# A change to a kernel

A Trainium2 kernel in Tile. Each change is traced through the code before it is run; then its result is given, and at the end why.

## The inputs

From the reference program:

~~~python
D_MODEL = 2048
BATCH = 1
SEQ = 512
DEPTH = 1
GRID_W = 64
CTX_LEN = 256
D_MIX = D_MODEL
D_ATTN = D_MIX // 2
D_RWKV = D_MIX - D_ATTN
HEAD_DIM = 64
N_HEADS_A = D_ATTN // HEAD_DIM
N_KV_HEADS = 4
GQA_GROUP = N_HEADS_A // N_KV_HEADS
WINDOW = 128
BLOCK = 128
BAND = BLOCK + 2 * WINDOW
ROPE_BASE = 10000.0
RWKV_HEAD = 64
N_HEADS_R = D_RWKV // RWKV_HEAD
D_DECAY_LORA = max(32, int(round(1.8 * D_RWKV ** 0.5 / 32)) * 32)
D_AAA_LORA = max(32, int(round(1.8 * D_RWKV ** 0.5 / 32)) * 32)
D_GATE_LORA = max(32, int(round(0.6 * D_RWKV ** 0.8 / 32)) * 32)
D_FF = -(-(8 * D_MODEL) // (3 * 256)) * 256
NORM_EPS = 1e-6
LNX_EPS = 64e-5
MASK_VALUE = -1e30
ATTN_SPLITS = (D_ATTN, N_KV_HEADS * HEAD_DIM, N_KV_HEADS * HEAD_DIM)
RWKV_SPLITS = (D_RWKV, D_RWKV, D_RWKV, D_DECAY_LORA, D_DECAY_LORA, D_AAA_LORA, D_AAA_LORA, D_GATE_LORA)
D_IN_ATTN = sum(ATTN_SPLITS)
D_IN_RWKV = sum(RWKV_SPLITS)
D_IN = D_IN_ATTN + D_IN_RWKV
F32 = jnp.float32
def setup_inputs(seed: int = 0) -> dict:
    key = jax.random.key(seed)
    ks = jax.random.split(key, 27)
    nrm = lambda k, shape, s: jax.random.normal(k, shape, jnp.float32) * s
    uni = lambda k, shape, lo, hi: jax.random.uniform(k, shape, jnp.float32, lo, hi)
    L = DEPTH
    return {
        'x': nrm(ks[0], (BATCH, SEQ, D_MODEL), 1.0),
        'c': nrm(ks[1], (BATCH, D_MODEL), 1.0),
        'ctx': nrm(ks[2], (BATCH, CTX_LEN, D_MODEL), 1.0),
        'c_ctx': nrm(ks[3], (D_MODEL,), 1.0),
        'ada_w': nrm(ks[4], (L, D_MODEL, 6 * D_MODEL), 0.5 * D_MODEL ** -0.5),
        'ada_b': nrm(ks[5], (L, 6 * D_MODEL), 0.02),
        'norm1_g': 1.0 + nrm(ks[6], (L, D_MODEL), 0.05),
        'norm2_g': 1.0 + nrm(ks[7], (L, D_MODEL), 0.05),
        'w_in': nrm(ks[8], (L, D_MODEL, D_IN), D_MODEL ** -0.5),
        'attn_sink': nrm(ks[9], (L, N_HEADS_A), 0.5),
        'ts_prev': uni(ks[10], (L, D_IN_RWKV), 0.0, 0.5),
        'ts_next': uni(ks[11], (L, D_IN_RWKV), 0.0, 0.5),
        'w0': uni(ks[12], (L, 2, D_RWKV), -4.0, 1.0),
        'w_up': nrm(ks[13], (L, 2, D_DECAY_LORA, D_RWKV), 0.1),
        'a0': nrm(ks[14], (L, 2, D_RWKV), 0.5),
        'a_up': nrm(ks[15], (L, 2, D_AAA_LORA, D_RWKV), 0.1),
        'k_k': 0.85 + nrm(ks[16], (L, D_RWKV), 0.05),
        'k_a': 1.0 + nrm(ks[17], (L, D_RWKV), 0.05),
        'r_k': nrm(ks[18], (L, D_RWKV), 0.1),
        'g_up': nrm(ks[19], (L, D_GATE_LORA, D_RWKV), D_GATE_LORA ** -0.5),
        'lnx_g': 1.0 + nrm(ks[20], (L, D_RWKV), 0.05),
        'lnx_b': nrm(ks[21], (L, D_RWKV), 0.02),
        'w_out': nrm(ks[22], (L, D_MIX, D_MODEL), D_MIX ** -0.5),
        'ffn_w1': nrm(ks[23], (L, D_MODEL, D_FF), D_MODEL ** -0.5),
        'ffn_w3': nrm(ks[24], (L, D_MODEL, D_FF), D_MODEL ** -0.5),
        'ffn_w2': nrm(ks[25], (L, D_FF, D_MODEL), D_FF ** -0.5),
        'final_norm_g': 1.0 + nrm(ks[26], (D_MODEL,), 0.05),
    }
def setup_inputs(seed=0):
    import zlib
    import numpy as np
    out = dict(_drawn_inputs(seed))
    spreads = {}
    factors = {'ada_b': 2.687,
     'norm1_g': 4.976,
     'norm2_g': 15.475,
     'attn_sink': 8.0,
     'w_up': 3.761,
     'k_k': 200.0,
     'k_a': 5.019,
     'lnx_g': 64.0,
     'lnx_b': 200.0}
    for name, (base, spread) in spreads.items():
        noise = np.random.default_rng([zlib.crc32(name.encode()), seed]).standard_normal(out[name].shape)
        drawn = base * np.exp(spread * noise) if base else spread * noise
        out[name] = jnp.asarray(drawn.astype(out[name].dtype))
    for name, factor in factors.items():
        out[name] = (out[name] * factor).astype(out[name].dtype)
    return out
~~~

## The kernel

This version passes the check below. Parts that the changes do not touch are left out, as marked.

~~~python
import math
from contextlib import ExitStack
import numpy as np
import concourse.bass as bass
import concourse.tile as tile
from concourse import bass_utils, mybir
from concourse._compat import with_exitstack
F32 = mybir.dt.float32
F32R = mybir.dt.float32r
F16 = mybir.dt.float16
BF16 = mybir.dt.bfloat16
AF = mybir.ActivationFunctionType
ALU = mybir.AluOpType
PSUM = bass.MemoryType.PSUM
DRAM = bass.MemoryType.DRAM
P = 128
D = 2048
KT = D // P
T = 512
C = 256
TA = C + T
NC_ = TA // 64
NCC = C // 64
DFF = 5632
NFF = DFF // P
FCH = 4
FPC = NFF // FCH
KAPPA = math.exp(-0.5)
C0 = 32.0
LOG_A, LOG_D = 0, 1
T_K0, T_V, T_Q, T_LORA, T_GATE, T_PAIR = 0, 2, 4, 12, 14, 16
PC = {}
_o = 0
for _n, _w in (("n1g", 16), ("n2g", 16), ("fng", 16), ("adab", 96), ("mup", 28), ("mun", 28), ("w0", 16), ("a0", 16),
               ("kk", 8), ("ka", 8), ("rk", 8), ("lng", 8), ("lnb", 8), ("sink", 16), ("c", 32)):
    PC[_n] = (_o, _w)
    _o += _w
NPC = _o
LEVELS = (1, 2, 4, 8, 16, 32)
NB = 4
POOL_LEVELS = (3, 4)
@with_exitstack
def hybrid_layer_kernel(ctx: ExitStack, tc: tile.TileContext, xT, ctxT, pcol, ada_w, w_in, lora_up, w_out, w13, w2,
                        c_f32, c_rwkv, c_rope, c_mask, out, dbg=None):
    nc = tc.nc
    dbg = dbg or {}
    const = ctx.enter_context(tc.tile_pool(name="const", bufs=1))
    dram = ctx.enter_context(tc.tile_pool(name="dram", bufs=1, space=DRAM))
    ps_mm = ctx.enter_context(tc.tile_pool(name="ps_mm", bufs=2, space=PSUM))
    par = const.tile([P, NPC], F32, name="par")
    nc.sync.dma_start(par, pcol)
    cf = const.tile([P, 5 * P + 64], F32, name="cf")
    nc.sync.dma_start(cf, c_f32)
    ident, ones, bones, center, bmean = (cf[:, i * P:(i + 1) * P] for i in range(5))
    istack = cf[:, 5 * P:5 * P + 64]
    def pc(name, i=0, n=1):
        o = PC[name][0]
        return par[:, o + i:o + i + n]
    modT = const.tile([P, 96, 2], F32, name="modT")
    cst = const.tile([P, 8], F32, name="cst")
    for i, v in enumerate((1e-6, 64e-5, -KAPPA * C0, KAPPA * C0, 0.0)):
        nc.vector.memset(cst[:, i:i + 1], v)
    EPS, LNEPS, NKC, PKC, ZERO = (cst[:, i:i + 1] for i in range(5))
    wp = None
    def split_weight(src, n):
        raw = wp.tile([P, 1024], F32, tag="raw", name="raw", bufs=3)
        hi = wp.tile([P, 1024], F32R, tag="whi", name="whi")
        lo = wp.tile([P, 1024], F32R, tag="wlo", name="wlo")
        nc.sync.dma_start(raw[:, :n], src)
        with tc.high_priority():
            nc.scalar.activation(hi[:, :n], raw[:, :n], AF.Copy)
            nc.vector.tensor_tensor(lo[:, :n], raw[:, :n], hi[:, :n].bitcast(F32), op=ALU.subtract)
        return hi, lo
    def mm3(ps, whi, wlo, hhi, hlo, first, last):
        nc.tensor.matmul(ps, lhsT=whi, rhs=hhi, start=first, stop=False)
        nc.tensor.matmul(ps, lhsT=whi, rhs=hlo, start=False, stop=False)
        nc.tensor.matmul(ps, lhsT=wlo, rhs=hhi, start=False, stop=last)
    def rsqrt_newton(pool, x, n, lnscale, lnbias, tag):
        v = pool.tile([P, n], F32, tag=tag + "v", name="rs_v", bufs=1)
        nc.scalar.activation(v, x, AF.Identity, bias=lnbias, scale=lnscale)
        l = pool.tile([P, n], F32, tag=tag + "l", name="rs_l", bufs=1)
        nc.scalar.activation(l, v, AF.Ln)
        y = pool.tile([P, n], F32, tag=tag + "y", name="rs_y", bufs=1)
        nc.scalar.activation(y, l, AF.Exp, scale=-0.5)
        nc.scalar.activation(l, y, AF.Square)
        nc.vector.scalar_tensor_tensor(v, v, -0.5, l, op0=ALU.mult, op1=ALU.mult)
        nc.vector.scalar_tensor_tensor(y, v, 1.5, y, op0=ALU.add, op1=ALU.mult)
        return y
    def ada_group(pool, psp, pstag, siluT, sel, j, nbuf=2):
        ps = psp.tile([P, 512], F32, tag=pstag, name="ps_ada")
        for q in range(4):
            a = pool.tile([P, 4, 512], F32, tag="ada", name="ada", bufs=nbuf)
            nc.sync.dma_start(a, ada_w[j, q])
            for i in range(4):
                nc.tensor.matmul(ps[32 * i:32 * i + 32, :], lhsT=siluT[:, 4 * q + i, :], rhs=a[:, i, :],
                                 start=(q == 0), stop=(q == 3))
        ad = pool.tile([P, 512], F32, tag="adas", name="adas", bufs=1)
        nc.scalar.activation(ad, ps, AF.Copy)
        pt = psp.tile([P, 512], F32, tag=pstag, name="ps_adat")
        for i in range(4):
            nc.tensor.matmul(pt[:, 2 * i:2 * i + 2], lhsT=ad[:, i * P:(i + 1) * P], rhs=sel, start=True, stop=True)
        nc.vector.tensor_tensor(modT[:, 4 * j:4 * j + 4, :], pt[:, 0:8].rearrange("p (a b) -> p a b", b=2),
                                pc("adab", 4 * j, 4).unsqueeze(2).broadcast_to([P, 4, 2]), op=ALU.add)
    mixd = dram.tile([KT, P, T], F32, name="mixd")
    NP_ = 8
    ltd = [[dram.tile([P, NC_, 192], F32, name=f"ltd{p}_{d}") for d in range(2)] for p in range(NP_)]
    bkd = [[dram.tile([P, NC_, P], F32, name=f"bkd{p}_{d}") for d in range(2)] for p in range(NP_)]
    vtd = [dram.tile([2, 64, NC_, 64], F32, name=f"vtd{p}") for p in range(NP_)]
    bvd = [dram.tile([P, T], F32, name=f"bvd{p}") for p in range(NP_)]
    p1d = [dram.tile([KT, P, T], F32, name=f"p1d{f}") for f in range(2)]
    gtd = [dram.tile([P, T], F32, name=f"gtd{p}") for p in range(NP_)]
    siluT = const.tile([P, KT, 32], F32, name="siluT")
    gall = const.tile([P, 16, NC_], F32, name="gall")
    sel = const.tile([P, 2], F32, name="sel")
    with ExitStack() as hs:
        hp = hs.enter_context(tc.tile_pool(name="hp", bufs=1))
        hhi = hp.tile([P, KT, T], F32R, name="hhi")
        hlo = hp.tile([P, KT, T], F32R, name="hlo")
        chi = hp.tile([P, KT, C], F32R, name="chi")
        clo = hp.tile([P, KT, C], F32R, name="clo")
        with tc.tile_pool(name="st", bufs=2) as st, tc.tile_pool(name="ps_st", bufs=2, space=PSUM) as ps_st:
            nc.vector.memset(siluT, 0.0)
            cc = pc("c", 0, 32)
            th = st.tile([P, 32], F32, name="th", bufs=1)
            nc.scalar.activation(th, cc, AF.Tanh, scale=0.5)
            nc.vector.tensor_scalar(th, th, 0.5, 0.5, op0=ALU.mult, op1=ALU.add)
            nc.vector.tensor_tensor(siluT[:, :, 0:2], th.rearrange("p (k v) -> p k v", v=2),
                                    cc.rearrange("p (k v) -> p k v", v=2), op=ALU.mult)
            nc.vector.tensor_reduce(sel[:, 0:1], ident[:, 0:128:32], axis=mybir.AxisListType.X, op=ALU.add)
            nc.vector.tensor_reduce(sel[:, 1:2], ident[:, 1:128:32], axis=mybir.AxisListType.X, op=ALU.add)
            xs = st.tile([P, KT, T], F32, name="xs", bufs=1)
            cs = st.tile([P, KT, C], F32, name="cs", bufs=1)
# ... lines 133 to 140 left out
            for src, n in ((xs, T), (cs, C)):
                pss = ps_mm.tile([P, 512], F32, tag="mm", name="ps_ss")
                for k in range(KT):
                    sq = st.tile([P, T], F32, tag="sq", name="sq")
# ... lines 145 to 150 left out
            gsc = const.tile([P, KT, 2], F32, name="gsc")
# ... lines 152 to 154 left out
            for k in range(KT):
                for src, hi, lo, n, v in ((xs, hhi, hlo, T, 0), (cs, chi, clo, C, 1)):
                    sc, sh = gsc[:, k, v:v + 1], modT[:, k, v:v + 1]
                    nc.scalar.activation(hi[:, k, :], src[:, k, :], AF.Identity, bias=sh, scale=sc)
                    h32 = st.tile([P, T], F32, tag="h32", name="h32")
# ... lines 160 to 164 left out
        wp = hs.enter_context(tc.tile_pool(name="wp", bufs=2))
        def z_tile(j, with_ctx):
            ps = ps_mm.tile([P, 512], F32, tag="mm", name="ps_z")
# ... lines 168 to 174 left out
            if with_ctx:
                psc = ps_mm.tile([P, 512], F32, tag="mm", name="ps_zc")
# ... lines 177 to 182 left out
        with tc.tile_pool(name="at", bufs=2) as at, tc.tile_pool(name="ps_at", bufs=2, space=PSUM) as ps_at:
            rope = at.tile([P, 2, T], F32, name="rope", bufs=1)
            nc.sync.dma_start(rope, c_rope)
            mf = at.tile([P, 2 * P], F32, tag="rsh", name="mf")
            nc.sync.dma_start(mf, c_mask)
            mbf = at.tile([P, 2 * P], BF16, name="mbf", bufs=1)
            nc.vector.tensor_copy(mbf, mf)
            id_bf = at.tile([P, P], BF16, name="id_bf", bufs=1)
            nc.vector.tensor_copy(id_bf, ident)
            shuf = [(i + 16) % 32 for i in range(32)]
            def rotate(ps, dst):
                sh = at.tile([P, T], F32, tag="rsh", name="rsh")
                nc.vector.stream_shuffle(sh, ps, shuf)
                nc.vector.tensor_tensor(dst, ps, rope[:, 0, :], op=ALU.mult)
                nc.vector.tensor_tensor(sh, sh, rope[:, 1, :], op=ALU.mult)
                nc.vector.tensor_tensor(dst, dst, sh, op=ALU.add)
            kT = [at.tile([P, TA], F32, name=f"kT{g}", bufs=1) for g in range(2)]
# ... lines 200 to 203 left out
            vt = at.tile([P, 6, 256], F32, name="vt", bufs=1)
            psv = [ps_at.tile([P, 2, 512], F32, tag="s", name="ps_v") for _ in range(2)]
            psv = [t_[:, u, 0:256] for t_ in psv for u in range(2)]
            psv += [ps_at.tile([P, 512], F32, tag="pt", name="ps_v2")[:, 0:256] for _ in range(2)]
# ... lines 208 to 223 left out
            def q_tiles(g):
                for i in range(4):
                    ps, _ = z_tile(T_Q + 4 * g + i, False)
                    qT[g, i] = at.tile([P, T], F32, tag=f"q{i}", name=f"q{g}{i}")
                    rotate(ps, qT[g, i])
            def attention(g):
                for b in range(4):
# ... lines 231 to 234 left out
                    PT = [at.tile([P, 5, 4, P], F32, tag=f"PT{e}", name=f"PT{e}", bufs=1) for e in range(2)]
                    for i in range(4):
                        s = [ps_at.tile([P, 2, 512], F32, tag="s", name="ps_s") for _ in range(2)]
# ... lines 238 to 267 left out
                        mx = at.tile([P, 2], F32, tag="mx", name="mx")
                        den = at.tile([P, 2], F32, tag="den", name="den")
                        es = at.tile([P, 2], F32, tag="es", name="es")
                        pr = at.tile([P, 2, 5 * P], F32, tag="pr", name="pr")
# ... lines 272 to 291 left out
                        for e in range(2):
                            pt = ps_at.tile([P, 4, P], F32, tag="pt", name="ps_pt")
# ... lines 294 to 296 left out
                        if nk == 5:
                            pt = ps_at.tile([P, 4, P], F32, tag="pt", name="ps_pt5")
# ... lines 299 to 302 left out
                    pv = ps_mm.tile([P, 512], F32, tag="mm", name="ps_pv")
# ... lines 304 to 309 left out
                    ao = at.tile([P, 4, P], F32, tag="ao", name="ao")
# ... lines 311 to 316 left out
        if "attn" in dbg:
            with tc.tile_pool(name="dbgp", bufs=1) as dp:
                tt = dp.tile([P, 8, T], F32, name="tt")
# ... lines 320 to 322 left out
        with tc.tile_pool(name="pp", bufs=1) as pp, tc.tile_pool(name="ps_pp", bufs=2, space=PSUM) as ps_pp:
            reset = pp.tile([P, NC_ * 65], F16, name="reset")
            reset32 = pp.tile([P, NC_ * 65], F32, tag="t", name="reset32", bufs=5)
            nc.sync.dma_start(reset32, c_rwkv[:, 1024:1024 + NC_ * 65])
            nc.vector.tensor_copy(reset, reset32)
            cmid = pp.tile([P, 28], F32, name="cmid")
            nc.vector.tensor_tensor(cmid, pc("mup", 0, 28), pc("mun", 0, 28), op=ALU.add)
            nc.vector.tensor_scalar(cmid, cmid, -1.0, 1.0, op0=ALU.mult, op1=ALU.add)
            w0h = pp.tile([P, 32], F32, name="w0h")
            nc.vector.tensor_scalar(w0h[:, 0:16], pc("w0", 0, 16), 0.5, None, op0=ALU.mult)
            nc.vector.tensor_scalar(w0h[:, 16:32], pc("a0", 0, 16), 0.5, None, op0=ALU.mult)
            kah = pp.tile([P, 16], F32, name="kah")
            nc.vector.tensor_scalar(kah[:, 0:8], pc("ka", 0, 8), 0.5, None, op0=ALU.mult)
            nc.vector.tensor_scalar(kah[:, 8:16], pc("ka", 0, 8), -0.5, 1.0, op0=ALU.mult, op1=ALU.add)
            def shifted(j, dst, with_ctx, off=C):
                ps, psc = z_tile(j, with_ctx)
                i = j - T_LORA
                parts = [(ps, off, T)]
                if with_ctx:
                    parts.append((psc, 0, C))
                for src, o, n in parts:
                    nc.scalar.activation(dst[:, o:o + n], src[:, :n], AF.Identity, bias=ZERO, scale=cmid[:, i:i + 1])
                    nc.vector.scalar_tensor_tensor(dst[:, o + 1:o + n], src[:, 0:n - 1], pc("mup", i),
                                                   dst[:, o + 1:o + n], op0=ALU.mult, op1=ALU.add)
                    nc.vector.scalar_tensor_tensor(dst[:, o:o + n - 1], src[:, 1:n], pc("mun", i),
                                                   dst[:, o:o + n - 1], op0=ALU.mult, op1=ALU.add)
            wd = pp.tile([P, TA], F32, name="wd")
            ad = pp.tile([P, TA], F32, name="ad")
            gd = pp.tile([P, 2, T], F32, name="gd")
# ... lines 352 to 358 left out
            def lora_mm(lu, col, src, d):
                ps = ps_pp.tile([P, 1024], F32, tag="lo", name="ps_lo")
                r = slice(64 * d, 64 * d + 64)
                nc.tensor.matmul(ps[:, 0:T], lhsT=lu[r, col:col + P], rhs=src[r, C:], start=True, stop=True)
                nc.tensor.matmul(ps[:, T:TA], lhsT=lu[r, col:col + P], rhs=src[r, :C], start=True, stop=True)
                return ps
            for p in range(8):
                lu = pp.tile([P, 512], F32, tag="lu", name="lu", bufs=2)
                nc.sync.dma_start(lu, lora_up[p])
                k_ = pp.tile([P, TA], F32, tag="k", name="k_", bufs=2)
                v_ = pp.tile([P, TA], F32, tag="v", name="v_", bufs=2)
                r_ = pp.tile([P, T], F32, tag="r", name="r_", bufs=2)
                shifted(T_PAIR + 3 * p, k_, True)
                kk = pp.tile([P, TA], F32, tag="kk", name="kk")
                sq = pp.tile([P, NC_ * 65], F32, tag="t", name="sq", bufs=5)
                nc.scalar.activation(sq[:, :TA], k_, AF.Square, scale=pc("kk", p))
                pn = ps_pp.tile([P, 1024], F32, tag="nn", name="ps_nn", bufs=1)
                nc.tensor.matmul(pn[:, 0:T], lhsT=bones, rhs=sq[:, :T], start=True, stop=True)
                nc.tensor.matmul(pn[:, T:TA], lhsT=bones, rhs=sq[:, T:TA], start=True, stop=True)
                vv = pp.tile([P, NC_ * 65], F32, tag="t", name="vv", bufs=5)
                yy = pp.tile([P, NC_ * 65], F32, tag="t", name="yy", bufs=5)
# ... lines 380 to 388 left out
                pv = ps_pp.tile([P, 1024], F32, tag="lo", name="ps_vt")
                for b in range(6):
                    nc.tensor.transpose(pv[:, b * P:(b + 1) * P], v_[:, b * P:(b + 1) * P], ident)
                vs = pp.tile([P, NC_ * 65], F32, tag="t", name="vs", bufs=5)
# ... lines 393 to 398 left out
                ks = pp.tile([P, T], F32, tag="ks", name="ks")
                for d in range(2):
                    pw = lora_mm(lu, 0, wd, d)
                    sig = pp.tile([P, NC_, 65], F32, tag="t", name="sig", bufs=5)
# ... lines 403 to 409 left out
                    cum = pp.tile([P, NC_, 65], F32, tag="t", name="cum", bufs=5)
# ... lines 411 to 427 left out
                    lt = pp.tile([P, NC_, 192], F32, tag="lt", name="lt")
                    bk = pp.tile([P, NC_, P], F32, tag="bk", name="bk", bufs=2)
                    kk3 = kk.rearrange("p (c x) -> p c x", x=64)
                    pa = lora_mm(lu, P, ad, d)
                    ta = pp.tile([P, NC_ * 65], F32, tag="t", name="ta", bufs=5)[:, :TA]
# ... lines 433 to 435 left out
                    kd = pp.tile([P, NC_ * 65], F32, tag="t", name="kd", bufs=5)[:, :TA]
# ... lines 437 to 459 left out
                pb = ps_pp.tile([P, 1024], F32, tag="nn", name="ps_bg", bufs=1)
                nc.tensor.matmul(pb[:, 0:T], lhsT=bones, rhs=ks, start=True, stop=True)
                bv = pp.tile([P, T], F32, tag="bv", name="bv")
# ... lines 463 to 466 left out
                gt = pp.tile([P, T], F32, tag="bv", name="gt", bufs=1)
                nc.scalar.copy(gt, pb[:, T:2 * T])
                nc.sync.dma_start(gtd[p], gt)
    if "prep" in dbg:
        with tc.tile_pool(name="dbgp", bufs=2) as dp:
            for n_, src, w in (("lt", ltd[1][0], NC_ * 192), ("lt1", ltd[1][1], NC_ * 192), ("bk", bkd[1][0], NC_ * P),
                               ("bv", bvd[1], T), ("gt", gtd[1], T)):
                tt = dp.tile([P, w], F32, tag="tt", name="tt")
# ... lines 475 to 477 left out
    with ExitStack() as rc:
        rp = rc.enter_context(tc.tile_pool(name="rp", bufs=NB))
        inv = rc.enter_context(tc.tile_pool(name="inv", bufs=2))
        gn = rc.enter_context(tc.tile_pool(name="gn", bufs=1))
        ad_ = rc.enter_context(tc.tile_pool(name="ad_", bufs=2))
        wo = rc.enter_context(tc.tile_pool(name="wo", bufs=2))
        ps_r = rc.enter_context(tc.tile_pool(name="ps_r", bufs=2, space=PSUM))
        mk = gn.tile([P, 1024], F32, name="mk")
# ... lines 486 to 488 left out
        i16 = gn.tile([P, 64], F16, name="i16")
        nc.vector.tensor_copy(i16, istack)
        H = 6
        own = [slice(0, 64), slice(64, 128)]
        oth = [slice(64, 128), slice(0, 64)]
        halves = [[[0, 1, 2, 3, 4, 5], [6, 7, 8, 9, 10, 11]], [[0, 1, 2, 3, 10, 11], [4, 5, 6, 7, 8, 9]]]
        order = [[[0, 1, 2, 3, 4, 5], [6, 7, 8, 9, 10, 11]], [[3, 2, 1, 0, 11, 10], [9, 8, 7, 6, 5, 4]]]
        def runs(chunks):
            out_, s_ = [], 0
            for i in range(1, H + 1):
                if i == H or chunks[i] != chunks[i - 1] + 1:
                    out_.append((s_, chunks[s_], i - s_))
                    s_ = i
            return out_
        bd = {}
        for n_, m_ in (("A", 2), ("B", 2 * len(POOL_LEVELS)), ("P", 2), ("Q", 2), ("Z", 2), ("E", 2)):
            for i in range(m_):
                t_ = gn.tile([P, H, P], F16, name=f"bd{n_}{i}")
                nc.gpsimd.memset(t_, 0.0)
                bd[n_, i] = t_
        def diag(t_, h, s_=slice(None)):
            return t_[own[h], s_, 64 * h:64 * h + 64]
        items, vals = {}, {}
        def values(p, hf):
            SV = [rp.tile([P, 2, H, 64], F32, tag=f"SV{h}", name=f"SV{h}", bufs=2) for h in range(2)]
            UV = [rp.tile([P, 2, H, 64], F32, tag=f"UV{h}", name=f"UV{h}", bufs=2) for h in range(2)]
            for h in range(2):
                for d in range(2):
                    for s_, c, n in runs(halves[d][hf]):
                        for t_ in (SV, UV):
                            nc.sync.dma_start(t_[h][oth[h], d, s_:s_ + n, :], vtd[p][h, :, c:c + n, :])
            vals[p, hf] = (SV, UV)
        def item(p, d, hf):
            L = rp.tile([P, H, 192], F32, tag="L", name="L", bufs=2)
            RT = rp.tile([P, H, 64], F32, tag="RT", name="RT")
            TK = [rp.tile([P, H, 64], F32, tag=f"TK{h}", name=f"TK{h}") for h in range(2)]
            AB = [rp.tile([P, H, P], F32, tag=f"AB{h}", name=f"AB{h}") for h in range(2)]
            ZF = rp.tile([P, H, 64], F32, tag="ZF", name="ZF")
            BK = rp.tile([P, H, P], F32, tag="BK", name="BK", bufs=2)
            for s_, c, n in runs(halves[d][hf]):
                nc.sync.dma_start(BK[:, s_:s_ + n, :], bkd[p][d][:, c:c + n, :])
                nc.sync.dma_start(L[:, s_:s_ + n, :], ltd[p][d][:, c:c + n, :])
                if c + n > NCC:
                    c_ = max(c, NCC)
                    nc.sync.dma_start(RT[:, s_ + c_ - c:s_ + n, :], ltd[p][d][:, c_:c + n, 128:192])
            items[p, d, hf] = (RT, TK, AB, ZF)
            yield
            for s_ in range(0, H, 2):
                n = P if hf == 0 and s_ < NCC else 192
                for h in range(2):
                    pa = ps_r.tile([P, 2, 192], F32, tag="i", name="ps_a", bufs=4)
                    for u in range(2):
                        nc.tensor.matmul(pa[:, u, :n], lhsT=BK[own[h], s_ + u, :], rhs=L[own[h], s_ + u, :n],
                                         start=True, stop=True)
                    nc.scalar.copy(TK[h][:, s_:s_ + 2, :], pa[:, :, 0:64])
                    nc.vector.tensor_tensor(AB[h][:, s_:s_ + 2, 0:n - 64], pa[:, :, 64:n],
                                            amask[d][:, 0:n - 64].unsqueeze(1).broadcast_to([P, 2, n - 64]),
                                            op=ALU.mult)
                    yield
            idb = i16.unsqueeze(1).broadcast_to([P, H, 64])
            Z = inv.tile([P, H, 64], F16, tag=f"Z{d}", name="Z0")
            A16 = bd["A", d]
            def lm(l, h, d=d):
                return lmask[d][l][own[h]].unsqueeze(1).broadcast_to([64, H, 64])
            for h in range(2):
                nc.vector.tensor_tensor(Z[own[h]], AB[h][own[h], :, 0:64], lm(0, h), op=ALU.mult)
                nc.scalar.copy(diag(A16, h), AB[h][own[h], :, 0:64])
            nc.vector.tensor_tensor(Z, Z, idb, op=ALU.add)
            B = {}
            for l in POOL_LEVELS:
                B[l] = bd["B", 2 * POOL_LEVELS.index(l) + d]
                for h in range(2):
                    nc.gpsimd.tensor_tensor(diag(B[l], h), AB[h][own[h], :, 0:64], lm(l, h), op=ALU.mult)
            yield
            def units(lhs, rhs):
                ps = ps_r.tile([P, H, 64], F32, tag="i", name="ps_i", bufs=4)
                for s_ in range(H):
                    nc.tensor.matmul(ps[:, s_, :], lhsT=lhs[:, s_, :], rhs=rhs(s_), start=True, stop=True)
                return ps
            def spread(b, fn):
                for h in range(2):
                    fn(h, diag(b, h))
                return b
            for l in range(1, 6):
                Tm = inv.tile([P, H, 64], F16, tag=f"T{d}", name="Tm", bufs=1)
# ... lines 574 to 581 left out
                elif l in B:
                    Pm = spread(bd["P", d], lambda h, o: nc.scalar.copy(o, ps[own[h]]))
                else:
                    Pm = spread(bd["P", d], lambda h, o: nc.vector.tensor_tensor(o, ps[own[h]], lm(l, h, 1 - d),
                                                                                   op=ALU.mult))
                yield
                ps2 = units(Pm, lambda s_: Z[:, s_, :])
                Zn = inv.tile([P, H, 64], F16, tag=f"Z{d}", name="Zn")
                nc.vector.tensor_tensor(Zn, Z, ps2, op=ALU.add)
                Z = Zn
                yield
            Zb = spread(bd["Z", d], lambda h, o: nc.scalar.copy(o, Z[own[h]]))
            ps3 = units(Zb, lambda s_: i16)
            T32 = inv.tile([P, H, 64], F32, tag=f"T32{d}", name="T32", bufs=1)
            nc.scalar.copy(T32, ps3)
            TI = inv.tile([P, H, 64], F16, tag=f"TI{d}", name="TI", bufs=1)
            nc.gpsimd.tensor_tensor(TI, T32, istack.unsqueeze(1).broadcast_to([P, H, 64]), op=ALU.subtract)
            yield
            ps4 = ps_r.tile([P, H, 64], F32, tag="i", name="ps_e", bufs=4)
            for s_ in range(H):
                for h in range(2):
                    nc.tensor.matmul(ps4[own[h], s_, :], lhsT=AB[h][own[h], s_, 0:64], rhs=T32[own[h], s_, :],
                                     start=True, stop=True)
            ET = spread(bd["E", d], lambda h, o: nc.vector.tensor_tensor(o, ps4[own[h]], TI[own[h]], op=ALU.subtract))
            yield
            ps5 = units(ET, lambda s_: Z[:, s_, :])
            nc.vector.tensor_tensor(ZF, Z, ps5, op=ALU.add)
            for h in range(2):
                nc.scalar.copy(AB[h][own[h], :, 0:64], L[own[h], :, 64:128])
            yield
        ys = {}
        def chain(p, hf):
            SV, UV = vals[p, hf]
            its = [items.pop((p, d, hf)) for d in range(2)]
            if hf == 0:
                ys[p] = gn.tile([P, T], F32, tag="y", name="y", bufs=2)
                for d in range(2):
                    for h in range(2):
                        nc.gpsimd.memset(SV[h][own[h], d, halves[d][0].index(order[d][0][0]), :], 0.0)
            y = ys[p]
            for i in range(H):
                step = H * hf + i
                cs = [order[d][hf][i] for d in range(2)]
                sl = [halves[d][hf].index(cs[d]) for d in range(2)]
                lat = step >= NCC
                last = step == NC_ - 1
                c1 = ps_r.tile([P, 2, 2, 64], F32, tag="c1", name="ps_c1", bufs=1)
                c2 = ps_r.tile([P, 2, 2, 64], F32, tag="c2", name="ps_c2", bufs=1)
                R, U = c1[:, 0], c1[:, 1]
                for d in range(2):
                    for h in range(2):
                        nc.tensor.matmul(R[own[h], d, :], lhsT=its[d][2][h][:, sl[d], 0:64], rhs=SV[h][:, d, sl[d], :],
                                         start=True, stop=True)
                Rs = gn.tile([P, 2, 64], F32, tag="R", name="R", bufs=2)
                nc.scalar.copy(Rs, R)
                for d in range(2):
                    for h in range(2):
                        nc.tensor.matmul(U[own[h], d, :], lhsT=its[d][3][own[h], sl[d], :], rhs=Rs[own[h], d, :],
                                         start=True, stop=True)
                both = slice(sl[0], H + sl[1] + 1, H + sl[1] - sl[0])
                for h in range(2):
                    nc.scalar.copy(UV[h][own[h]].rearrange("p d s x -> p (d s) x")[:, both, :], U[own[h]])
                if not last:
                    for d in range(2):
                        for h in range(2):
                            nc.tensor.matmul(c2[own[h], 0, d, :], lhsT=its[d][1][h][:, sl[d], :],
                                             rhs=UV[h][:, d, sl[d], :], start=True, stop=True)
                    if i < H - 1:
                        nSV, sn = SV, [halves[d][hf].index(order[d][hf][i + 1]) for d in range(2)]
                    else:
                        nSV, sn = vals[p, 1][0], [halves[d][1].index(order[d][1][0]) for d in range(2)]
                    for h in range(2):
                        for d in range(2):
                            nc.vector.scalar_tensor_tensor(nSV[h][own[h], d, sn[d], :], SV[h][own[h], d, sl[d], :],
                                                           gall[own[h], 2 * p + d, cs[d]:cs[d] + 1],
                                                           c2[own[h], 0, d, :], op0=ALU.mult, op1=ALU.add)
                if lat:
                    for d in range(2):
                        for h in range(2):
                            nc.tensor.matmul(c2[own[h], 1, d, :], lhsT=UV[h][:, d, sl[d], :],
                                             rhs=its[d][2][h][:, sl[d], 64:128], start=True, stop=False)
                        for h in range(2):
                            nc.tensor.matmul(c2[own[h], 1, d, :], lhsT=SV[h][own[h], d, sl[d], :],
                                             rhs=its[d][0][own[h], sl[d], :], start=False, stop=True)
                    for d in range(2):
                        yc = y[:, (cs[d] - NCC) * 64:(cs[d] - NCC + 1) * 64]
                        if step < NCC + (NC_ - NCC) // 2:
                            nc.scalar.copy(yc, c2[:, 1, d, :])
                        else:
                            nc.vector.tensor_tensor(yc, yc, c2[:, 1, d, :], op=ALU.add)
                yield
        def finish(p):
            y = ys.pop(p)
            bv = gn.tile([P, T], F32, tag="bv", name="bv")
            gt = gn.tile([P, T], F32, tag="gt", name="gt")
            nc.sync.dma_start(bv, bvd[p])
            nc.sync.dma_start(gt, gtd[p])
            py = ps_mm.tile([P, 512], F32, tag="mm", name="ps_y")
            nc.tensor.matmul(py, lhsT=center, rhs=y, start=True, stop=True)
            sq = gn.tile([P, T], F32, tag="sq", name="sq")
            nc.scalar.activation(sq, py, AF.Square)
            pv = ps_mm.tile([P, 512], F32, tag="mm", name="ps_var")
            nc.tensor.matmul(pv, lhsT=bmean, rhs=sq, start=True, stop=True)
            rs = rsqrt_newton(gn, pv, T, 1.0, LNEPS, "rs")
            nc.vector.tensor_tensor(y, py, rs, op=ALU.mult)
            nc.vector.tensor_scalar(y, y, pc("lng", p), pc("lnb", p), op0=ALU.mult, op1=ALU.add)
            nc.vector.tensor_tensor(y, y, bv, op=ALU.add)
            nc.vector.tensor_tensor(y, y, gt, op=ALU.mult)
            nc.sync.dma_start(mixd[8 + p], y)
        mhi = wo.tile([P, 4, T], F32R, name="mhi", bufs=1)
        mlo = wo.tile([P, 4, T], F32R, name="mlo", bufs=1)
        def out_part(u):
            f, j = u // KT, u % KT
            if j == 0:
                for k in range(4):
                    m = wo.tile([P, T], F32, tag="raw", name="m")
                    nc.sync.dma_start(m, mixd[4 * f + k])
                    nc.scalar.activation(mhi[:, k, :], m, AF.Copy)
                    nc.vector.tensor_tensor(mlo[:, k, :], m, mhi[:, k, :].bitcast(F32), op=ALU.subtract)
            raw = wo.tile([P, T], F32, tag="raw", name="raw")
            hi = wo.tile([P, T], F32R, tag="whi", name="hi")
            lo = wo.tile([P, T], F32R, tag="wlo", name="lo")
            nc.sync.dma_start(raw, w_out[j, 0][:, T * f:T * f + T])
            nc.scalar.activation(hi, raw, AF.Copy)
            nc.vector.tensor_tensor(lo, raw, hi.bitcast(F32), op=ALU.subtract)
            ps = ps_mm.tile([P, 512], F32, tag="mm", name="ps_op")
            for k in range(4):
                mm3(ps, hi[:, k * P:(k + 1) * P], lo[:, k * P:(k + 1) * P], mhi[:, k, :], mlo[:, k, :], k == 0, k == 3)
            st_ = wo.tile([P, T], F32, tag="st", name="st_")
            nc.scalar.copy(st_, ps)
            nc.sync.dma_start(p1d[f][j], st_)
        seq = [(p, hf) for p in range(8) for hf in range(2)]
        def item_stream():
            for p, hf in seq:
                values(p, hf)
                yield from (None for _ in zip(item(p, 0, hf), item(p, 1, hf)))
        def chain_stream():
            for q, (p, hf) in enumerate(seq):
                yield from chain(p, hf)
                if hf:
                    finish(p)
        NST = 1 + 6 + 1 + 10 + 3
        st_i, st_c = item_stream(), chain_stream()
        for _ in range(NST):
            next(st_i)
        for q in range(len(seq)):
            for i in range(H):
                next(st_c)
                for _ in range(NST * i // H, NST * (i + 1) // H):
                    next(st_i, None)
# ... lines 732 to 735 left out
                if i == 3:
                    ada_group(ad_, ps_mm, "mm", siluT, sel, 8 + q)
        next(st_c, None)
    if "mix" in dbg:
        with tc.tile_pool(name="dbgp", bufs=1) as dp:
            tt = dp.tile([P, 8, T], F32, name="tt")
            nc.sync.dma_start(tt, mixd[8:16].rearrange("i p t -> p i t"))
            nc.sync.dma_start(dbg["mix"], tt)
            tm = dp.tile([P, 96, 2], F32, name="tm")
            nc.vector.tensor_copy(tm, modT)
            nc.sync.dma_start(dbg["mod"], tm)
        return
    with ExitStack() as fc:
        xp = fc.enter_context(tc.tile_pool(name="xp", bufs=1))
        wk = fc.enter_context(tc.tile_pool(name="wk", bufs=2))
        wf = fc.enter_context(tc.tile_pool(name="wf", bufs=2))
        ps_f = fc.enter_context(tc.tile_pool(name="ps_f", bufs=2, space=PSUM))
        WT = FPC * P
        def split2(src, n):
            raw = wf.tile([P, WT], F32, tag="raw", name="raw", bufs=3)
            hi = wf.tile([P, WT], F32R, tag="whi", name="whi")
            lo = wf.tile([P, WT], F32R, tag="wlo", name="wlo")
            nc.sync.dma_start(raw[:, :n], src)
            with tc.high_priority():
                nc.scalar.activation(hi[:, :n], raw[:, :n], AF.Copy)
                nc.vector.tensor_tensor(lo[:, :n], raw[:, :n], hi[:, :n].bitcast(F32), op=ALU.subtract)
            return hi, lo
        ahi = xp.tile([P, KT, T], F32R, name="ahi")
        alo = xp.tile([P, KT, T], F32R, name="alo")
        x1 = xp.tile([P, KT, T], F32, name="x1")
        acc = xp.tile([P, T], F32, name="acc")
        for k in range(8):
            m = wk.tile([P, T], F32, tag="t", name="m", bufs=4)
# ... lines 769 to 773 left out
        def squares(j):
            sq = wk.tile([P, T], F32, tag="t", name="sq", bufs=4)
            nc.scalar.activation(sq if j else acc, x1[:, j, :], AF.Square)
            if j:
                nc.vector.tensor_tensor(acc, acc, sq, op=ALU.add)
        def rstd():
            ps = ps_f.tile([P, 512], F32, tag="o", name="ps_st")
            nc.tensor.matmul(ps, lhsT=ones, rhs=acc, start=True, stop=True)
            return rsqrt_newton(wk, ps, T, 1.0 / D, EPS, "rs")
        op = ExitStack()
        opp = op.enter_context(tc.tile_pool(name="opp", bufs=2))
        for j in range(KT):
            pr = [opp.tile([P, T], F32, tag=f"pr{f}", name="pr") for f in range(2)]
# ... lines 787 to 789 left out
            ps = ps_mm.tile([P, 512], F32, tag="mm", name="ps_o")
# ... lines 791 to 799 left out
        gs2 = xp.tile([P, KT], F32, name="gs2")
# ... lines 801 to 805 left out
        for k in range(KT):
            h32 = wk.tile([P, T], F32, tag="t", name="h32", bufs=4)
# ... lines 808 to 812 left out
        gp = fc.enter_context(tc.tile_pool(name="gp", bufs=1))
        ghi = gp.tile([P, FPC, T], F32R, name="ghi")
        glo = gp.tile([P, FPC, T], F32R, name="glo")
        for f in range(FCH):
            for i in range(FPC):
                pp2 = []
                for m_ in range(2):
                    ps = ps_f.tile([P, 512], F32, tag=f"u{m_}", name="ps_u")
# ... lines 821 to 827 left out
                th = wk.tile([P, T], F32, tag="th", name="th")
# ... lines 829 to 833 left out
            for j in range(KT):
                whi, wlo = split2(w2[f, j], WT)
                ps = ps_f.tile([P, 512], F32, tag="o", name="ps_d")
# ... lines 837 to 844 left out
        for j in range(KT):
            o = wk.tile([P, T], F32, tag="t", name="o", bufs=4)
            nc.vector.scalar_tensor_tensor(o, x1[:, j, :], pc("fng", j), rs, op0=ALU.mult, op1=ALU.mult)
            nc.sync.dma_start(out[j], o)
def host_layout(x, c, ctx, c_ctx, ada_w, ada_b, norm1_g, norm2_g, w_in, attn_sink, ts_prev, ts_next, w0, w_up, a0, a_up,
                k_k, k_a, r_k, g_up, lnx_g, lnx_b, w_out, ffn_w1, ffn_w3, ffn_w2, final_norm_g):
    f = np.float32
    a = {}
    def colT(m):
        return np.ascontiguousarray(m.T.reshape(KT, P, -1).transpose(1, 0, 2))
# ... lines 855 to 868 left out
    def cols(m):
        z = np.zeros(m.shape[:-1] + (96,), m.dtype)
        return np.concatenate([m[..., first], z, m[..., pairs]], -1)
# ... lines 872 to 876 left out
    def col(m):
        return m.reshape(-1, P).T
# ... lines 879 to 889 left out
    wo = w_out[0].copy()
# ... lines 891 to 897 left out
def shape_constants():
# ... lines 899 to 902 left out
    istack = np.tile(np.eye(64, dtype=f), (2, 1))
# ... lines 904 to 915 left out
    cr = np.tile(np.concatenate(cr, 1).astype(f), (2, 1))
# ... lines 917 to 921 left out
    tok = np.arange(T)
    ang = np.stack([(tok // 64).astype(f)[:, None] * freqs[None, :], (tok % 64).astype(f)[:, None] * freqs[None, :]])
    cos, sin = np.cos(ang).astype(f), np.sin(ang).astype(f)
    ch = np.arange(P)
    axis, half, fr = (ch % 64) // 32, (ch % 32) // 16, ch % 16
    c_rope = np.stack([cos[axis, :, fr], sin[axis, :, fr] * np.where(half == 0, -1, 1).astype(f)[:, None]], 1)
    q, k = np.arange(P)[:, None], np.arange(P)[None, :]
    c_mask = np.concatenate([np.where(k >= q, 0, -1e30), np.where(k <= q, 0, -1e30)], 1).astype(f)
    return {"c_f32": c_f32, "c_rwkv": c_rwkv, "c_rope": c_rope.astype(f), "c_mask": c_mask}
_INS = ["xT", "ctxT", "pcol", "ada_w", "w_in", "lora_up", "w_out", "w13", "w2", "c_f32", "c_rwkv", "c_rope", "c_mask"]
def kernel(**inputs):
    import concourse.bacc as _bacc
    from concourse.bass_utils import run_bass_kernel_spmd as _run
    arrays = host_layout(**{n: np.asarray(v) for n, v in inputs.items()})
    nc = _bacc.Bacc("TRN2", target_bir_lowering=False, num_devices=1)
    args = {}
    for name in _INS:
        a = arrays[name]
        args[name] = nc.dram_tensor(name, a.shape, mybir.dt.from_np(a.dtype), kind="ExternalInput").ap()
    out = nc.dram_tensor("out", (KT, P, T), F32, kind="ExternalOutput").ap()
    with tile.TileContext(nc) as tc:
        hybrid_layer_kernel(tc, *[args[n] for n in _INS], out)
    r = _run(nc, [arrays], core_ids=[0])
    o = r.results[0]["out"]
    return np.ascontiguousarray(o.reshape(D, T).T)[None]
~~~

## The check

Each version is built for the chip and then run in the instruction-level simulator with its race detector on. The run must end, and the outputs must be finite and agree with the reference within bounds. A version can fail by a data race, a semaphore race, a deadlock, NaN or inf, wrong values, a read of memory that it has not written, or a refusal by the build. The simulator fills memory that was never written with NaN and refuses most reads of bytes that still belong to an earlier tile. Tile gives a tile its slot at its first write; tiles of one tag take their slots in the order in which the code first writes them, while other ready work may be reordered; a deadlock over slots is found when the kernel is built. The race detector takes semaphore waits and drains, with what follows from them, as order. Queue order serves between TensorE's matmuls and transposes, except in the row-tile case below; on another engine it does not order a compute instruction's write after an earlier compute instruction's read, whatever the distance. It also counts as data races, when nothing orders them, two engines on one PSUM bank and 32-partition quadrant, reads included; two matmuls from different row tiles of one tiling mode into one bank and quadrant; and two Pool instructions in which different Q7 cores both read or both write the same 16 partitions, the cores being counted from each operand's start partition. A wait on an engine's compute instruction covers its earlier compute instructions. Most reads of SBUF or PSUM bytes last written under another tensor's name are refused, padding included.

## Change 1, to the kernel above

~~~diff
--- before.py
+++ after.py
@@ -37,7 +37,7 @@
     _o += _w
 NPC = _o
 LEVELS = (1, 2, 4, 8, 16, 32)
-NB = 4
+NB = 6
 POOL_LEVELS = (3, 4)
 @with_exitstack
 def hybrid_layer_kernel(ctx: ExitStack, tc: tile.TileContext, xT, ctxT, pcol, ada_w, w_in, lora_up, w_out, w13, w2,
@@ -101,6 +101,21 @@
             nc.tensor.matmul(pt[:, 2 * i:2 * i + 2], lhsT=ad[:, i * P:(i + 1) * P], rhs=sel, start=True, stop=True)
         nc.vector.tensor_tensor(modT[:, 4 * j:4 * j + 4, :], pt[:, 0:8].rearrange("p (a b) -> p a b", b=2),
                                 pc("adab", 4 * j, 4).unsqueeze(2).broadcast_to([P, 4, 2]), op=ALU.add)
+    def ada_group_pool(pool, psp, pstag, j):
+        acc = pool.tile([P, 512], F32, tag="adas", name="acc", bufs=1)
+        nc.gpsimd.memset(acc, 0.0)
+        for q in range(8):
+            a = pool.tile([P, 2, 512], F32, tag="ada", name="ada")
+            nc.sync.dma_start(a, ada_w[j, q // 2][:, 2 * (q % 2):2 * (q % 2) + 2, :])
+            for i in range(2):
+                k = 2 * q + i
+                nc.gpsimd.scalar_tensor_tensor(acc, a[:, i, :], siluT[:, k, 0:1], acc, op0=ALU.mult, op1=ALU.add)
+            yield
+        pt = psp.tile([P, 512], F32, tag=pstag, name="ps_adat")
+        for i in range(4):
+            nc.tensor.matmul(pt[:, i:i + 1], lhsT=acc[:, i * P:(i + 1) * P], rhs=ones[:, 0:1], start=True, stop=True)
+        nc.vector.tensor_tensor(modT[:, 4 * j:4 * j + 4, 0], pt[:, 0:4], pc("adab", 4 * j, 4), op=ALU.add)
+        yield
     mixd = dram.tile([KT, P, T], F32, name="mixd")
     NP_ = 8
     ltd = [[dram.tile([P, NC_, 192], F32, name=f"ltd{p}_{d}") for d in range(2)] for p in range(NP_)]
@@ -501,14 +516,18 @@
                     s_ = i
             return out_
         bd = {}
-        for n_, m_ in (("A", 2), ("B", 2 * len(POOL_LEVELS)), ("P", 2), ("Q", 2), ("Z", 2), ("E", 2)):
+        for n_, m_ in (("A", 2), ("B", 2 * len(POOL_LEVELS)), ("P", 2), ("Q", 2), ("Z", 2)):
             for i in range(m_):
                 t_ = gn.tile([P, H, P], F16, name=f"bd{n_}{i}")
                 nc.gpsimd.memset(t_, 0.0)
                 bd[n_, i] = t_
+        Lz = [[gn.tile([P, H, 192], F32, name=f"L{d}{h}") for h in range(2)] for d in range(2)]
+        for d in range(2):
+            for h in range(2):
+                nc.gpsimd.memset(Lz[d][h][oth[h]], 0.0)
         def diag(t_, h, s_=slice(None)):
             return t_[own[h], s_, 64 * h:64 * h + 64]
-        items, vals = {}, {}
+        fronts, items, vals = {}, {}, {}
         def values(p, hf):
             SV = [rp.tile([P, 2, H, 64], F32, tag=f"SV{h}", name=f"SV{h}", bufs=2) for h in range(2)]
             UV = [rp.tile([P, 2, H, 64], F32, tag=f"UV{h}", name=f"UV{h}", bufs=2) for h in range(2)]
@@ -518,33 +537,38 @@
                         for t_ in (SV, UV):
                             nc.sync.dma_start(t_[h][oth[h], d, s_:s_ + n, :], vtd[p][h, :, c:c + n, :])
             vals[p, hf] = (SV, UV)
-        def item(p, d, hf):
-            L = rp.tile([P, H, 192], F32, tag="L", name="L", bufs=2)
-            RT = rp.tile([P, H, 64], F32, tag="RT", name="RT")
+        def front(p, d, hf):
+            L = Lz[d]
             TK = [rp.tile([P, H, 64], F32, tag=f"TK{h}", name=f"TK{h}") for h in range(2)]
             AB = [rp.tile([P, H, P], F32, tag=f"AB{h}", name=f"AB{h}") for h in range(2)]
-            ZF = rp.tile([P, H, 64], F32, tag="ZF", name="ZF")
             BK = rp.tile([P, H, P], F32, tag="BK", name="BK", bufs=2)
             for s_, c, n in runs(halves[d][hf]):
                 nc.sync.dma_start(BK[:, s_:s_ + n, :], bkd[p][d][:, c:c + n, :])
-                nc.sync.dma_start(L[:, s_:s_ + n, :], ltd[p][d][:, c:c + n, :])
-                if c + n > NCC:
-                    c_ = max(c, NCC)
-                    nc.sync.dma_start(RT[:, s_ + c_ - c:s_ + n, :], ltd[p][d][:, c_:c + n, 128:192])
-            items[p, d, hf] = (RT, TK, AB, ZF)
+                for h in range(2):
+                    nc.sync.dma_start(L[h][own[h], s_:s_ + n, :], ltd[p][d][own[h], c:c + n, :])
+            fronts[p, d, hf] = (TK, AB)
             yield
             for s_ in range(0, H, 2):
                 n = P if hf == 0 and s_ < NCC else 192
                 for h in range(2):
                     pa = ps_r.tile([P, 2, 192], F32, tag="i", name="ps_a", bufs=4)
                     for u in range(2):
-                        nc.tensor.matmul(pa[:, u, :n], lhsT=BK[own[h], s_ + u, :], rhs=L[own[h], s_ + u, :n],
+                        nc.tensor.matmul(pa[:, u, :n], lhsT=BK[:, s_ + u, :], rhs=L[h][:, s_ + u, :n],
                                          start=True, stop=True)
                     nc.scalar.copy(TK[h][:, s_:s_ + 2, :], pa[:, :, 0:64])
                     nc.vector.tensor_tensor(AB[h][:, s_:s_ + 2, 0:n - 64], pa[:, :, 64:n],
                                             amask[d][:, 0:n - 64].unsqueeze(1).broadcast_to([P, 2, n - 64]),
                                             op=ALU.mult)
                     yield
+        def inverse(p, d, hf):
+            TK, AB = fronts.pop((p, d, hf))
+            RT = rp.tile([P, H, 64], F32, tag="RT", name="RT", bufs=4)
+            ZF = rp.tile([P, H, 64], F32, tag="ZF", name="ZF", bufs=4)
+            items[p, d, hf] = (RT, TK, AB, ZF)
+            for s_, c, n in runs(halves[d][hf]):
+                if c + n > NCC:
+                    c_ = max(c, NCC)
+                    nc.sync.dma_start(RT[:, s_ + c_ - c:s_ + n, :], ltd[p][d][:, c_:c + n, 128:192])
             idb = i16.unsqueeze(1).broadcast_to([P, H, 64])
             Z = inv.tile([P, H, 64], F16, tag=f"Z{d}", name="Z0")
             A16 = bd["A", d]
@@ -602,12 +626,13 @@
                 for h in range(2):
                     nc.tensor.matmul(ps4[own[h], s_, :], lhsT=AB[h][own[h], s_, 0:64], rhs=T32[own[h], s_, :],
                                      start=True, stop=True)
-            ET = spread(bd["E", d], lambda h, o: nc.vector.tensor_tensor(o, ps4[own[h]], TI[own[h]], op=ALU.subtract))
+            ET = spread(bd["Z", d], lambda h, o: nc.vector.tensor_tensor(o, ps4[own[h]], TI[own[h]], op=ALU.subtract))
             yield
             ps5 = units(ET, lambda s_: Z[:, s_, :])
             nc.vector.tensor_tensor(ZF, Z, ps5, op=ALU.add)
             for h in range(2):
-                nc.scalar.copy(AB[h][own[h], :, 0:64], L[own[h], :, 64:128])
+                for s_, c, n in runs(halves[d][hf]):
+                    nc.sync.dma_start(AB[h][own[h], s_:s_ + n, 0:64], ltd[p][d][own[h], c:c + n, 64:128])
             yield
         ys = {}
         def chain(p, hf):
@@ -678,7 +703,7 @@
             nc.sync.dma_start(gt, gtd[p])
             py = ps_mm.tile([P, 512], F32, tag="mm", name="ps_y")
             nc.tensor.matmul(py, lhsT=center, rhs=y, start=True, stop=True)
-            sq = gn.tile([P, T], F32, tag="sq", name="sq")
+            sq = gn.tile([P, T], F32, tag="rsl", name="sq", bufs=1)
             nc.scalar.activation(sq, py, AF.Square)
             pv = ps_mm.tile([P, 512], F32, tag="mm", name="ps_var")
             nc.tensor.matmul(pv, lhsT=bmean, rhs=sq, start=True, stop=True)
@@ -707,35 +732,43 @@
             ps = ps_mm.tile([P, 512], F32, tag="mm", name="ps_op")
             for k in range(4):
                 mm3(ps, hi[:, k * P:(k + 1) * P], lo[:, k * P:(k + 1) * P], mhi[:, k, :], mlo[:, k, :], k == 0, k == 3)
-            st_ = wo.tile([P, T], F32, tag="st", name="st_")
+            st_ = wo.tile([P, T], F32, tag="raw", name="st_")
             nc.scalar.copy(st_, ps)
             nc.sync.dma_start(p1d[f][j], st_)
         seq = [(p, hf) for p in range(8) for hf in range(2)]
-        def item_stream():
+        def front_stream():
+            for p, hf in seq:
+                yield from (None for _ in zip(front(p, 0, hf), front(p, 1, hf)))
+        def inverse_stream():
             for p, hf in seq:
                 values(p, hf)
-                yield from (None for _ in zip(item(p, 0, hf), item(p, 1, hf)))
+                yield from (None for _ in zip(inverse(p, 0, hf), inverse(p, 1, hf)))
         def chain_stream():
             for q, (p, hf) in enumerate(seq):
                 yield from chain(p, hf)
                 if hf:
                     finish(p)
-        NST = 1 + 6 + 1 + 10 + 3
-        st_i, st_c = item_stream(), chain_stream()
-        for _ in range(NST):
-            next(st_i)
+        def advance(st, n):
+            for _ in range(n):
+                next(st, None)
+        NF, NI = 1 + 6, 1 + 10 + 3
+        st_f, st_i, st_c = front_stream(), inverse_stream(), chain_stream()
+        advance(st_f, NF)
+        for i in range(NI):
+            advance(st_i, 1)
+            advance(st_f, NF * (i + 1) // NI - NF * i // NI)
         for q in range(len(seq)):
+            st_a = ada_group_pool(ad_, ps_mm, "mm", 8 + q)
             for i in range(H):
-                next(st_c)
-                for _ in range(NST * i // H, NST * (i + 1) // H):
-                    next(st_i, None)
+                advance(st_c, 1)
+                advance(st_i, NI * (i + 1) // H - NI * i // H)
+                advance(st_f, NF * (i + 1) // H - NF * i // H)
                 if i == 1:
                     out_part(2 * q)
                 if i == 4:
                     out_part(2 * q + 1)
-                if i == 3:
-                    ada_group(ad_, ps_mm, "mm", siluT, sel, 8 + q)
-        next(st_c, None)
+                advance(st_a, 1 if i < 3 else 2)
+        advance(st_c, 1)
     if "mix" in dbg:
         with tc.tile_pool(name="dbgp", bufs=1) as dp:
             tt = dp.tile([P, 8, T], F32, name="tt")
~~~

### Trace

1. Hunks in order.
   - `NB` goes 4 to 6: `rp` slots for `TK{h}`, `AB{h}`.
   - `ada_group_pool` is new: tags `adas` (1) and `ada` (2 slots, half size) in `ad_`, one `mm` bank, `modT[..., 0]`.
   - `bd` loses "E"; four `Lz` tiles [P,6,192] join `gn`, with `oth` halves cleared on Pool.
   - `item` splits into `front` (BK, L, TK, AB) and `inverse` (RT, ZF with 4 slots); the `pa` matmuls contract over 128 partitions.
   - `ET` uses `bd["Z", d]`; the final fill of `AB` becomes a DMA from `ltd`.
   - `sq` in `finish` shares `rsl`; `st_` in `out_part` shares `raw`.
   - Three streams replace two, and the ada generator advances per step.

2. Space in the recurrence scope, in bytes per partition.
   - `rp`: TK 2·6·1536 = 18432, AB 2·6·3072 = 36864, RT 6144, ZF 6144, BK 6144, SV and UV 4·2·3072 = 24576; sum 98304.
   - `gn`: mk 4096, i16 128, bd 12·1536 = 18432, Lz 4·4608 = 18432, R 1024, y 4096, bv and gt 4096, rsv/rsl/rsy 6144; sum 56448.
   - `inv`: Z 3072, T 1536, T32 3072, TI 1536; 9216.
   - `ad_`: 8192 + 2048 = 10240. `wo`: 16384 + 3·4096 = 28672.
   - `const`: 1280 + 2816 + 768 + 32 + 2048 + 768 + 32 + 128 = 7872.
   - Total 210752. The Trainium skill (SBUF) gives about 208 KiB usable, 212992. There are about 2,000 bytes spare over the printed tiles; lines 486-488 and 574-581 are unseen. It fits as printed.

3. Do the stream counts agree? `front` yields once after the loads and 3·2 times in the loop: 7 = NF. `inverse` yields 1, then 5·2, then after TI, ET and the AB fill: 14 = NI. No work follows either last yield, so `zip` stopping on the first generator loses nothing.
   The prologue emits front 0, then inverse 0 interleaved with all of front 1. In loop q: chain q, inverse q+1, front q+2. Per loop the advances sum to 14 and 7.
   At q=0 `items.pop` finds what inverse 0 stored, and inverse 1 pops front 1, complete since the prologue. At q=13 front 15 is emitted, at q=14 inverse 15; at q=15 both streams are exhausted and `next(st, None)` is harmless.

4. Can slots deadlock? While front q+2 is written, items q, q+1, q+2 hold TK and AB: 3·2 = 6 slots per tag, equal to NB. The slot needed is item q-1's, whose last reader in chain q-1 is already emitted, since chain q-1 runs in loop q-1.
   RT and ZF live in inverse and chain: 2·2 = 4 slots. SV and UV with 2 slots cover q and q+1; the hf=0 last step needs `vals[p, 1]`, set at i=0 of the same q. Every release wait points backward in code order. The shared `i` tag has four banks, each filled by matmuls and read by instructions emitted directly afterwards.

5. Is L complete and unharmed? `Lz[d][h][oth[h]]` is zeroed by Pool; DMAs write only `own[h]`, all six slots by `runs` (for d=1, hf=0: slots 0-3 chunks 0-3, slots 4-5 chunks 10-11). The matmul with `BK[:, s_+u, :]` adds BK's other half times exact zero, the old 64-row product. BK is loaded on all 128 partitions.
   L has one copy per d,h: the next front's DMA writes after the previous matmuls read it, an order Tile derives from the tile's accesses. The inverse no longer reads L, so front q+2 cannot clobber what inverse q+1 needs.

6. Late AB fill: `nc.sync.dma_start(AB[h][own[h], s_:s_ + n, 0:64], ltd[...][own[h], c:c + n, 64:128])` brings the same columns that L held. Earlier readers of that block are the Z and A16 setup, the Pool B products and the `ps4` matmuls; all are tracked accesses of AB. The chain's R matmul reads AB afterwards, with `oth` rows from the masked product. No gap remains.

7. `ET` overwrites `bd["Z", d]` while `ps3` may read it. T32 comes from ps3, ps4 from T32 and ET from ps4, so the data flow already puts ps3 first. The off-diagonal blocks stay zero.
   `sq` and `l` share one slot: sq's reader is the `pv` matmul, and `l` derives from `v`, which reads pv. `st_` in `raw`: the two slots alternate raw, st_, with m at j=0; every reader precedes the next claim.

8. Is the Pool ada arithmetic right? For q=0..7 the slice is `[:, 2*(q%2):+2, :]` of block q//2, and k = 2q+i = 4(q//2)+2(q%2)+i, the old index. q=7 gives k = 14, 15. `siluT[:, k, 0:1]` is stream v=0, written from `cc`.
   acc holds per-partition partial sums; `lhsT=acc[:, i*P:(i+1)*P]` against `ones[:, 0:1]` sums 128 partitions. `ones` is all ones, as `rstd` uses it with 1/D. Four one-column groups in a bank: each `start` clears bits, not data, per the Trainium skill (PSUM), and nothing accumulates across them.
   Yields: 8 + 1 = 9; advances 3·1 + 3·2 = 9, so the modT write is emitted at i=5.

9. Column 1 of modT is no longer written for j ≥ 8. Is it read? The printed v=1 reader is `modT[:, k, v:v + 1]` with k < 16, from the early groups. The `dbg` copy is not run by `kernel`. Lines 769-844 are partly unseen; gs2 of [P, KT] has room for one stream only.

10. Pool legality and cores. All operands of `nc.gpsimd.scalar_tensor_tensor` are fp32 in SBUF, none in PSUM, all starting at partition 0, so each core keeps its own 16 partitions in the accumulate chain. The Trainium skill does not say whether Pool takes this particular form; it names elementwise two-input work there as legal but slow. The `Lz` memsets start at 0 or 64, where beside Pool work from partition 0 different cores may serve the same partitions, although no other Pool instruction touches those tiles. acc's next memset awaits the matmuls through the slot release.

11. Weighing: no fault followed to a failure. The riskiest access is the DMA fill of the single-copy `Lz` beside earlier matmuls, closed by Tile's tracking of that tile; next come the three-item AB lifetime, closed by six slots, and the thin space margin. Residual doubt rests on the Pool instruction form and unseen tiles. The forecast is a pass.

Verdict before the run: it passes the check (chance of passing: 77 in 100).

### Result

The version was refused by the build.

~~~text
ValueError: I-7678: Engine Pool is invalid for TensorScalarPtr instruction. Must be DVE. A scalar_tensor_tensor runs only on the Vector engine (DVE), and the compiler refuses the program. Use nc.vector.scalar_tensor_tensor
  line 976, in kernel: hybrid_layer_kernel(tc, *[args[n] for n in _INS], out)
  line 770, in hybrid_layer_kernel: advance(st_a, 1 if i < 3 else 2)
  line 753, in advance: next(st, None)
  line 112, in ada_group_pool: nc.gpsimd.scalar_tensor_tensor(acc, a[:, i, :], siluT[:, k, 0:1], acc, op0=ALU.mult, op1=ALU.add)
~~~

## Trying a fix

The build refuses a scalar_tensor_tensor on Pool: it becomes a TensorScalarPtr instruction, which must be on DVE. Change 1 set this off with `nc.gpsimd.scalar_tensor_tensor(acc, a[:, i, :], siluT[:, k, 0:1], acc, ...)` in `ada_group_pool`. It is met when the first `advance(st_a, ...)` runs, at q = 0 and i = 0, so nothing emitted after it has been built. Step 10 only doubted the form. The other printed Pool instructions are `memset` and `tensor_tensor`; the printed scalar_tensor_tensor calls elsewhere use `nc.vector`. The repair has to form the same product and sum with a form Pool takes. The kernel already runs `nc.gpsimd.tensor_tensor` with a broadcast operand for `B[l]` and `TI`. Moving the line to `nc.vector` would also build, but would give up the Pool accumulation that the change introduces.

~~~diff
--- before.py
+++ after.py
@@ -108,7 +108,7 @@
             a = pool.tile([P, 2, 512], F32, tag="ada", name="ada")
             nc.sync.dma_start(a, ada_w[j, q // 2][:, 2 * (q % 2):2 * (q % 2) + 2, :])
+            nc.gpsimd.tensor_tensor(a, a, siluT[:, 2 * q:2 * q + 2, 0:1].broadcast_to([P, 2, 512]), op=ALU.mult)
             for i in range(2):
-                k = 2 * q + i
-                nc.gpsimd.scalar_tensor_tensor(acc, a[:, i, :], siluT[:, k, 0:1], acc, op0=ALU.mult, op1=ALU.add)
+                nc.gpsimd.tensor_tensor(acc, acc, a[:, i, :], op=ALU.add)
             yield
         pt = psp.tile([P, 512], F32, tag=pstag, name="ps_adat")
~~~

The product is taken in place in `a` and added to `acc`, so no tile or byte is added, and k = 2q+i still selects the `siluT` columns. Each operand starts at partition 0. The product rounds before the sum, which is small in fp32. The main risk is a fault the refusal hid: Pool work from partition 0 beside the mask products and `Lz` memsets that start at partition 64, where different cores may serve the same partitions, or the thin space margin. Chance of passing: 66 in 100.

The patched version passed the check.

The run confirms that the build takes `nc.gpsimd.tensor_tensor` with the broadcast `siluT` columns and that the outputs agree; the patched version was not run on a chip. The patch cures the fault for the check and keeps the sum on Pool, giving up the single fused instruction for a separate product. The feared core conflicts and the thin margin caused no failure. That the `nc.vector` form "would also build" was not tried. No other printed line that `kernel` runs needs mending.

## Why change 1 failed

The deciding rule is the build's own: a scalar_tensor_tensor is accepted only on the Vector engine. It acts while the program is being written out, so no schedule, slot or data value enters into it.

Before the change no printed line met this rule: the ada products were TensorE matmuls in `ada_group`, and each printed fused call was already on `nc.vector`.

On a chip. The build refuses this version, so no program exists and nothing reaches a chip.

The trace in hindsight. Step 10 went wrong. From the statement that elementwise two-input work on Pool is "legal but slow" it took comfort for a call with two tensors, a `[P, 1]` pointer scalar and two operations. Legality was carried from one instruction to another, and only dtype, memory and start partition were tested.

The printed code gave the warning. Each printed `scalar_tensor_tensor` before the change, in `rsqrt_newton`, `shifted`, `chain` and the final output, is on `nc.vector`; `ada_group_pool` was the first printed place to issue it on Pool.

Step 11 listed the instruction form only as residual doubt and ranked the `Lz` loads as the riskiest access, although the form is met at the first step of the first `ada_group_pool` generator. The counts recheck: 210752 bytes over the printed tiles, 7 and 14 yields, 9 ada advances. The patched version passed with the rest of the change in place, so no second fault lay behind the refusal for this check.

To carry over. When a change moves work to Pool, check each instruction's exact form for that engine, not only its dtypes, memories and partitions: `tensor_tensor` on Pool does not make `scalar_tensor_tensor` legal there, and the build accepts that one only on the Vector engine.
